# A change to a kernel

A Trainium2 kernel in Tile. Each change is traced through the code before it is run; then its result is given, and at the end why.

## The inputs

From the reference program:

~~~python
D_MODEL = 1024
BATCH = 1
SEQ = 1024
DEPTH = 1
N_HEADS = 8
N_KV_HEADS = 2
HEAD_DIM = 64
ATTN_WIDTH = N_HEADS * HEAD_DIM
CONV_CH = D_MODEL - ATTN_WIDTH
N_IDX_HEADS = 8
IDX_DIM = 64
TOPK_MAX = 256
CONV_K = 31
D_FF = 4 * D_MODEL
ROPE_THETA = 500000.0
Q_BLOCK = 128
EPS = 1e-6
SPLITS = (ATTN_WIDTH, N_KV_HEADS * HEAD_DIM, N_KV_HEADS * HEAD_DIM,
          N_IDX_HEADS * IDX_DIM, IDX_DIM, N_IDX_HEADS, 2 * CONV_CH)
D_IN = ATTN_WIDTH + 4 * N_KV_HEADS * HEAD_DIM // 2 + N_IDX_HEADS * IDX_DIM + IDX_DIM + N_IDX_HEADS + 2 * CONV_CH
kernel_name = "hybrid_dsa_conformer_adaln_layer"
_drawn_inputs = setup_inputs
def setup_inputs(seed: int = 0) -> dict:
    key = jax.random.key(seed)
    ks = jax.random.split(key, 20)
    f32 = jnp.float32
    nrm = lambda k, shp, s: jax.random.normal(k, shp, f32) * s
    x = jax.random.normal(ks[0], (BATCH, SEQ, D_MODEL), f32)
    c = jax.random.normal(ks[1], (BATCH, D_MODEL), f32)
    offset = jax.random.randint(ks[2], (BATCH, 1), 0, 1024, dtype=jnp.int32)
    positions = offset + jnp.arange(SEQ, dtype=jnp.int32)[None, :]
    return {
        "x": x,
        "c": c,
        "positions": positions,
        "w_ada": nrm(ks[3], (DEPTH, D_MODEL, 6 * D_MODEL), 0.5 * D_MODEL ** -0.5),
        "b_ada": nrm(ks[4], (DEPTH, 6 * D_MODEL), 0.01),
        "g_mix": 1.0 + nrm(ks[5], (DEPTH, D_MODEL), 0.02),
        "w_in": nrm(ks[6], (DEPTH, D_MODEL, D_IN), D_MODEL ** -0.5),
        "conv_w": nrm(ks[7], (DEPTH, CONV_K, CONV_CH), CONV_K ** -0.5),
        "conv_b": nrm(ks[8], (DEPTH, CONV_CH), 0.01),
        "conv_norm_g": 1.0 + nrm(ks[9], (DEPTH, CONV_CH), 0.02),
        "conv_norm_b": nrm(ks[10], (DEPTH, CONV_CH), 0.01),
        "w_out": nrm(ks[11], (DEPTH, D_MODEL, D_MODEL), D_MODEL ** -0.5),
        "g_mlp": 1.0 + nrm(ks[12], (DEPTH, D_MODEL), 0.02),
        "w_up": nrm(ks[13], (DEPTH, D_MODEL, D_FF), D_MODEL ** -0.5),
        "w_down": nrm(ks[14], (DEPTH, D_FF, D_MODEL), D_FF ** -0.5),
        "g_final": 1.0 + nrm(ks[15], (D_MODEL,), 0.02),
    }
def setup_inputs(seed=0):
    import zlib
    import numpy as np
    out = dict(_drawn_inputs(seed))
    spreads = {}
    factors = {'b_ada': 3.574,
     'g_mix': 8.0,
     'conv_b': 53.506,
     'conv_norm_g': 108.381,
     'conv_norm_b': 200.0,
     'g_mlp': 17.474,
     'g_final': 21.138}
    for name, (base, spread) in spreads.items():
        noise = np.random.default_rng([zlib.crc32(name.encode()), seed]).standard_normal(out[name].shape)
        drawn = base * np.exp(spread * noise) if base else spread * noise
        out[name] = __import__('jax').numpy.asarray(drawn.astype(out[name].dtype))
    for name, factor in factors.items():
        out[name] = (out[name] * factor).astype(out[name].dtype)
    return out
~~~

## The kernel

This version passes the check below. Parts that the changes do not touch are left out, as marked.

~~~python
from contextlib import ExitStack, contextmanager
from fractions import Fraction
import concourse.bass as bass
import concourse.tile as tile
from concourse import mybir
from concourse._compat import with_exitstack
from concourse.masks import make_identity
FT = mybir.dt.float32
FR = mybir.dt.float32r
BF = mybir.dt.bfloat16
I32 = mybir.dt.int32
U8 = mybir.dt.uint8
AF = mybir.ActivationFunctionType
OP = mybir.AluOpType
S = 1024
D = 1024
KD = D // 128
NB = S // 128
NH = 8
HD = 64
TOPK = 256
F_FF = 4096
CCH = 512
CK = 31
# ... lines 25 to 33 stand in the diff
def _part(value, bits):
    return Fraction(round(value * 2 ** bits), 2 ** bits)
C1 = _part(TWO_PI, 9)
C2 = _part(TWO_PI - C1, 21)
C3 = _part(TWO_PI - C1 - C2, 33)
# ... lines 39 to 41 left out
def layer(ctx, tc, x, c, positions, w_ada, b_ada, g_mix, w_in, conv_w, conv_b,
          conv_norm_g, conv_norm_b, w_out, g_mlp, w_up, w_down, g_final, out, dump=None):
    nc = tc.nc
    V, A, P, T, SP = nc.vector, nc.scalar, nc.gpsimd, nc.tensor, nc.sync
    x, positions = x[0], positions[0]
    w_ada, w_in, conv_w, w_out, w_up, w_down = (a[0] for a in (w_ada, w_in, conv_w, w_out, w_up, w_down))
    out = out[0]
    @contextmanager
    def prio(p):
        old = tc.cur_priority
        tc.cur_priority = p
        yield
        tc.cur_priority = old
    def dbg(name, ap):
        if dump and name in dump:
            SP.dma_start(dump[name], ap)
    const = ctx.enter_context(tc.tile_pool(name="const", bufs=1))
    wpool = ctx.enter_context(tc.tile_pool(name="wpool", bufs=1))
    big = ctx.enter_context(tc.tile_pool(name="big", bufs=1))
# ... lines 61 to 73 stand in the diff
        T.matmul(ps, ah, bh, start=first, stop=False)
        T.matmul(ps, ah, bl, start=False, stop=False)
        T.matmul(ps, al, bh, start=False, stop=last)
    def split_w(raw, n, lo_engine=None):
        hi = wpool.tile([128, 1024], FR, name="whi", bufs=4)
        lo = wpool.tile([128, 1024], FR, name="wlo", bufs=4)
        with prio(PR["feed"]):
            A.activation(hi[:, :n], raw[:, :n], AF.Copy)
            (lo_engine or P).tensor_tensor(lo[:, :n], raw[:, :n], hi[:, :n].bitcast(FT), op=OP.subtract)
        return hi, lo
    def load_w(srcs, nch, cols, lo_engine=None):
        raw = wpool.tile([128, 1024], FT, name="wraw", bufs=2)
        v = raw[:, :nch * cols].rearrange("p (k n) -> p k n", k=nch)
        o = 0
        for s, n in srcs:
            SP.dma_start(v[:, :, o:o + n], s)
            o += n
        hi, lo = split_w(raw, nch * cols, lo_engine)
        return (hi[:, :nch * cols].rearrange("p (k n) -> p k n", k=nch),
                lo[:, :nch * cols].rearrange("p (k n) -> p k n", k=nch))
    identr = const.tile([128, 128], FR, name="identr")
    ident = identr.bitcast(FT)
    ones = const.tile([128, 128], FT, name="ones")
    P.memset(ones, 1.0)
    vT = const.tile([128, 84], FT, name="vT")
    cwT = const.tile([128, 4, CK], FT, name="cwT")
# ... lines 100 to 108 left out
    cond = const.tile([128, 8], FT, name="cond")
    condb, bada, gmix, gmlp = vT[:, 0:8], vT[:, 8:56], vT[:, 56:64], vT[:, 64:72]
    convb, cng, cnb = vT[:, 72:76], vT[:, 76:80], vT[:, 80:84]
    def rsqrt(dst, ms, tmp, n):
        P.tensor_tensor(dst, ms, half_c[:, :n], op=OP.pow)
        V.tensor_tensor(tmp, ms, dst, op=OP.mult)
        V.tensor_tensor(tmp, tmp, dst, op=OP.mult)
        V.tensor_scalar(tmp, tmp, -0.5, 1.5, op0=OP.mult, op1=OP.add)
        V.tensor_tensor(dst, dst, tmp, op=OP.mult)
    q_d = dram.tile([S, 512], FT, name="q_d")
    qi_d = dram.tile([S, 512], FT, name="qi_d")
    x2_d = dram.tile([S, D], FT, name="x2_d")
    hT = {}
    with tc.tile_pool(name="start", bufs=1, reuse_waits="tile") as st:
# ... lines 123 to 159 left out
        V.tensor_scalar(mh, mh, 512.0, None, op0=OP.mult)
# ... lines 161 to 188 left out
        for g0 in (0, 4):
            col = slice(g0, g0 + 4)
            V.tensor_scalar(ms[:, col], ms[:, col], 1.0 / D, EPS, op0=OP.mult, op1=OP.add)
            rsqrt(rs[:, col], ms[:, col], tmp1[:, col], 4)
        for b in range(NB):
            V.tensor_scalar(xs[b], xs[b], rs[:, b:b + 1], None, op0=OP.mult)
            for q in range(2):
                t = tp_tile()
                for j in range(4):
                    k = 4 * q + j
                    T.transpose(t[:, j, :], xs[b][:, k * 128:(k + 1) * 128], ident)
                A.copy(xT[:, 4 * q:4 * q + 4, b * 128:(b + 1) * 128], t)
        accs = [st.tile([128, D], FT, name="acc", bufs=2) for _ in range(2)]
        for k in range(KD):
            for part in range(2):
                wa = st.tile([128, D], FT, name="wa", bufs=4)
                SP.dma_start(wa, w_ada[k * 128:(k + 1) * 128, part * D:(part + 1) * D])
                if k:
                    V.scalar_tensor_tensor(accs[part], wa, cond[:, k:k + 1], accs[part], op0=OP.mult, op1=OP.add)
                else:
                    V.tensor_scalar(accs[part], wa, cond[:, 0:1], None, op0=OP.mult)
        pa = mm_tile(16)
        for j in range(16):
            T.matmul(pa[:, j:j + 1], accs[j // 8][:, (j % 8) * 128:(j % 8 + 1) * 128], ones[:, 0:1],
                     start=True, stop=True)
        V.tensor_tensor(modT[:, 0:16], pa[:, 0:16], bada[:, 0:16], op=OP.add)
        sh1 = modT[:, 0:8]
# ... lines 216 to 222 stand in the diff
            for hf in range(2):
                hi, lo = hT[hf]
                A.activation(hi[:, k, :], xk[:, hf * 512:(hf + 1) * 512], AF.Copy)
                (V if (k + hf) % 2 == 0 else P).tensor_tensor(
                    lo[:, k, :], xk[:, hf * 512:(hf + 1) * 512], hi[:, k, :].bitcast(FT), op=OP.subtract)
        for k in range(KD):
            dbg("hT", xT[:, k, :]) if k == 0 else None
# ... lines 230 to 246 stand in the diff
            for i in range(gn):
                mm3(ps[i], hblk(g0 + i, k, 0), hblk(g0 + i, k, 1), *pieces[k], k == 0, k == KD - 1)
        for i in range(gn):
            tc.cur_priority = PR["evac"]
            kt = kk[(g0 + i) // 4][:, (g0 + i) % 4, :]
            A.copy(kt[:, 0:128], ps[i][:, 0:128])
            V.tensor_copy(vv[:, g0 + i, :], ps[i][:, 128:256])
            A.copy(kt[:, 128:192], ps[i][:, 256:320])
            V.tensor_scalar(wi[:, g0 + i, :], ps[i][:, 320:328], float(NH ** -0.5), None, op0=OP.mult)
    def rope(v3, b0, nb, heads, ta, tb_):
        n16 = v3
        n = max(nb, heads)
        cb, sb = (t[:, b0:b0 + nb, None, :].to_broadcast([128, n, 2, 8]) for t in (cs, sn))
        for dst, tab in ((ta, cb), (tb_, sb)):
            V.tensor_tensor(dst.rearrange("p h (u j) -> p h u j", u=2), n16.rearrange("p h (u j) -> p h u j", u=2),
                            tab, op=OP.mult)
        V.tensor_tensor(n16[:, :, 0:8], ta[:, :, 0:8], tb_[:, :, 8:16], op=OP.subtract)
        V.tensor_tensor(n16[:, :, 8:16], ta[:, :, 8:16], tb_[:, :, 0:8], op=OP.add)
# ... lines 265 to 272 stand in the diff
            src = kt[:, :, None, col:col + 64].to_broadcast([128, 4, 2, 64])
            nh = at.tile([128, 4, 2, 64], FR, name="nh", tag="pt", bufs=4)
            nl = at.tile([128, 4, 2, 64], FR, name="nl", tag="pt", bufs=4)
            V.tensor_copy(nh, src)
            V.tensor_tensor(nl, src, nh.bitcast(FT), op=OP.subtract)
            for n, dst in ((nh, hi), (nl, lo)):
                t = tp_tile(FR)
                for i in range(4):
                    T.transpose(t[:, i, :], n[:, i, :, :], identr)
# ... lines 282 to 289 stand in the diff
        A.activation(qs[:, :nh, 0, :], v, AF.Copy)
        V.tensor_tensor(qs[:, :nh, 1, :], v, qs[:, :nh, 0, :].bitcast(FT), op=OP.subtract)
        qT = []
        for h0 in range(0, nh, 4):
            t = tp_tile(FR)
            for i in range(4):
                T.transpose(t[:, i, :], qs[:, h0 + i, :, :], identr)
            qq = at.tile([128, 4, 128], FR, name="qT", bufs=3)
            (A.copy if h0 == 0 else V.tensor_copy)(qq, t.bitcast(FT))
            qT += [qq[:, i, :] for i in range(4)]
        return qT
    def spans(n):
# ... lines 302 to 310 stand in the diff
            else:
                V.tensor_scalar(acc, wa, cond[:, 0:1], None, op0=OP.mult)
        return acc
    def ada_row(part, dst, acc):
        SP.dma_start(dst, bcast_row(b_ada, part * D, D))
        for s in range(2):
            ps = psum.tile([128, 512], FT, name="po")
            T.matmul(ps, ones, acc[:, s * 512:(s + 1) * 512], start=True, stop=True)
            V.tensor_tensor(dst[:, s * 512:(s + 1) * 512], ps, dst[:, s * 512:(s + 1) * 512], op=OP.add)
    def ada_col(part, dst):
        acc = ada_part(part)
        ps = psum.tile([128, 8], FT, name="po")
        for k in range(KD):
            T.matmul(ps[:, k:k + 1], acc[:, k * 128:(k + 1) * 128], ones[:, 0:1], start=True, stop=True)
        V.tensor_tensor(dst, ps, bada[:, part * 8:part * 8 + 8], op=OP.add)
    sh2, a2 = modT[:, 16:24], modT[:, 24:32]
    gt1 = at.tile([128, D], FT, name="gt1")
    ada_row(2, gt1, ada_part(2))
# ... lines 329 to 337 stand in the diff
            w = []
            for k0 in (0, 4):
                h, l = load_w([(win(c0 + 256 * g, 256, k0, 4), 256)], 4, 256)
                w += [(h[:, i, :], l[:, i, :]) for i in range(4)]
            for b in blocks:
                ps = mm_tile(256)
                for k in range(KD):
                    mm3(ps, hblk(b, k, 0), hblk(b, k, 1), *w[k], k == 0, k == KD - 1)
                with prio(PR["evac"]):
                    qe = at.tile([128, 256], FT, name="qe", bufs=2)
                    A.copy(qe, ps)
                    rope(qe.rearrange("p (h d) -> p h d", d=64)[:, :, 0:16], b, 1, 4, *rtmp(4))
                    SP.dma_start(dst[b * 128:(b + 1) * 128, 256 * g:256 * g + 256], qe)
    def load_heads(src, b):
        qn = at.tile([128, 512], FT, name="qn", bufs=2)
# ... lines 353 to 359 stand in the diff
                ps = mc_tile(n)
                T.matmul(ps, qT[h], kih[:, s0:s0 + n], start=True, stop=False)
                T.matmul(ps, qT[h], kil[:, s0:s0 + n], start=False, stop=True)
                rl = at.tile([128, 512], FT, name="rl", tag="pt", bufs=4)[:, :n]
                A.activation(rl, ps, AF.Relu, scale=0.125)
                sc = score[b][:, s0:s0 + n]
                if h == 0:
                    V.tensor_scalar(sc, rl, wi[:, b, h:h + 1], None, op0=OP.mult)
                else:
                    V.scalar_tensor_tensor(sc, rl, wi[:, b, h:h + 1], sc, op0=OP.mult, op1=OP.add)
        d = score[b][:, b * 128:(b + 1) * 128]
# ... lines 371 to 412 stand in the diff
    def search(bs):
        n = len(bs)
# ... lines 415 to 421 stand in the diff
        V.tensor_scalar(bits[:, cols], flag[:, cols], -(1 << 30), None, op0=OP.bitwise_xor)
        for bit in range(30, -1, -1):
# ... lines 424 to 430 stand in the diff
                V.scalar_tensor_tensor(bits[:, col], bits[:, col], (1 << (bit - 1)) if bit else 0, flag[:, col],
# ... lines 432 to 438 stand in the diff
            V.tensor_scalar(thr, bits[:, col].bitcast(FT), -1.0, None, op0=OP.mult)
            e = at.tile([128, S], BF, name="e", tag="pt", bufs=4)[:, :L]
            count(b, thr, OP.is_gt, cnt, e)
            V.tensor_scalar(cnt[:, col], cnt[:, col], float(TOPK), 5.9604652e-08, op0=OP.is_ge, op1=OP.mult)
            V.tensor_scalar(thr2[:, col], thr, -1.0, None, op0=OP.mult)
            V.tensor_tensor(thr2[:, col], thr2[:, col], thr, op=OP.max)
            V.scalar_tensor_tensor(thr, thr2[:, col], cnt[:, col], thr, op0=OP.mult, op1=OP.add)
            count(b, thr, OP.is_gt, cnt, e)
            V.tensor_scalar(cnt[:, col], cnt[:, col], -1.0, float(TOPK), op0=OP.mult, op1=OP.add)
            r = at.tile([128, S], FT, name="r", tag="qs", bufs=1)[:, :L]
            V.tensor_scalar(e, score[b], thr, None, op0=OP.is_equal)
# ... lines 450 to 468 stand in the diff
                ps = mc_tile(n)
                T.matmul(ps, qT[h], kh[:, s0:s0 + n], start=True, stop=False)
                T.matmul(ps, qT[h], kl[:, s0:s0 + n], start=False, stop=True)
                V.tensor_tensor_reduce(sb[:, s0:s0 + n], ps, bias[b][:, s0:s0 + n], 1.0, NEG, op0=OP.add,
                                       op1=OP.max, accum_out=mx[:, i:i + 1])
            if len(sp) == 2:
                V.tensor_tensor(mx[:, 0:1], mx[:, 0:1], mx[:, 1:2], op=OP.max)
            V.tensor_scalar(mx[:, 2:3], mx[:, 0:1], -0.125, None, op0=OP.mult)
            A.activation(sb, sb, AF.Exp, bias=mx[:, 2:3], scale=0.125, accum_out=rsum[:, h:h + 1])
            for i0 in range(0, b + 1, 4):
                ni = min(4, b + 1 - i0)
                t = tp_tile()
                for i in range(ni):
                    T.transpose(t[:, i, :], sb[:, (i0 + i) * 128:(i0 + i + 1) * 128], ident)
                pt = at.tile([128, 4, 128], FT, name="pt", tag="pt", bufs=4)
                A.copy(pt[:, :ni, :], t[:, :ni, :])
                for i in range(ni):
                    T.matmul(po[:, h * 64:(h + 1) * 64], pt[:, i, :],
                             vv[:, i0 + i, 64 * (h // 4):64 * (h // 4) + 64],
                             start=(i0 + i == 0), stop=(i0 + i == b))
        rinv = at.tile([128, 8], FT, name="rinv", bufs=2)
        V.reciprocal(rinv, rsum)
        o = at.tile([128, 512], FT, name="o", tag="qn", bufs=2)
        V.tensor_tensor(o.rearrange("p (h d) -> p h d", d=64), po.rearrange("p (h d) -> p h d", d=64),
                        rinv[:, :, None].to_broadcast([128, 8, 64]), op=OP.mult)
        dbg(f"o{b}", o)
        t = tp_tile()
        for i in range(4):
            T.transpose(t[:, i, :], o[:, i * 128:(i + 1) * 128], ident)
        put(mix[b // 4], slice(0, 4), b, t)
    def put(pair, ks_, b, t):
        hi, lo = pair
        cols = slice((b % 4) * 128, (b % 4 + 1) * 128)
# ... lines 502 to 508 stand in the diff
        st6 = at.tile([128, 6], FT, name="st6", bufs=2)
        mv = at.tile([128, 4], FT, name="mv", bufs=2)
        V.bn_stats(st6, t.rearrange("p a b -> p (a b)"))
        V.bn_aggr(mv[:, 0:2], st6)
        V.tensor_scalar(mv[:, 1:2], mv[:, 1:2], EPS, None, op0=OP.add)
        rsqrt(mv[:, 2:3], mv[:, 1:2], mv[:, 3:4], 1)
        yn = at.tile([128, 4, 128], FT, name="yn", tag="qn", bufs=2)
        V.tensor_scalar(yn, t, mv[:, 0:1], mv[:, 2:3], op0=OP.subtract, op1=OP.mult)
        t = tp_tile()
        ys = at.tile([128, 4, 128], FT, name="ys", tag="pt", bufs=4)
        for j in range(4):
# ... lines 520 to 556 stand in the diff
            for k0 in (0, 4):
                h, l = load_w([(w_out[k0 * 128:(k0 + 4) * 128, n0 * 256:(n0 + 1) * 256]
                                .rearrange("(k p) n -> p k n", p=128), 256)], 4, 256)
                w += [(h[:, i, :], l[:, i, :]) for i in range(4)]
            cols = slice(n0 * 256, (n0 + 1) * 256)
            for b in range(4):
                ps = mm_tile(256)
                for k in range(KD):
                    mm3(ps, mh_[:, k, b * 128:(b + 1) * 128], ml_[:, k, b * 128:(b + 1) * 128], *w[k],
                        k == 0, k == KD - 1)
                with prio(PR["evac"]):
# ... lines 568 to 577 stand in the diff
            q4 = at.tile([128, 4], FT, name="q4", bufs=2)
            A.activation(jk, x2[b], AF.Square, accum_out=q4[:, 0:1])
# ... lines 580 to 618 stand in the diff
            h, l = load_w([(w_up[k0 * 128:(k0 + 4) * 128, f0:f0 + 256].rearrange("(k p) n -> p k n", p=128), 256)],
                          4, 256)
# ... lines 621 to 668 stand in the diff
    import numpy as _np
    import concourse.bacc as _bacc
    from concourse.bass_utils import run_bass_kernel_spmd as _run
    nc = _bacc.Bacc("TRN2", target_bir_lowering=False, num_devices=1)
# ... lines 673 to 677 left out
    args.append(nc.dram_tensor("out_0_dram", (1, S, D), FT, kind="ExternalOutput").ap())
# ... lines 679 to 682 left out
~~~

## The check

Each version is built for the chip and then run in the instruction-level simulator with its race detector on. The run must end, and the outputs must be finite and agree with the reference within bounds. A version can fail by a data race, a semaphore race, a deadlock, NaN or inf, wrong values, a read of memory that it has not written, or a refusal by the build. The simulator fills memory that was never written with NaN and refuses most reads of bytes that still belong to an earlier tile. Tile gives a tile its slot at its first write; tiles of one tag take their slots in the order in which the code first writes them, while other ready work may be reordered; a deadlock over slots is found when the kernel is built. The race detector takes semaphore waits and drains, with what follows from them, as order. Queue order serves between TensorE's matmuls and transposes, except in the row-tile case below; on another engine it does not order a compute instruction's write after an earlier compute instruction's read, whatever the distance. It also counts as data races, when nothing orders them, two engines on one PSUM bank and 32-partition quadrant, reads included; two matmuls from different row tiles of one tiling mode into one bank and quadrant; and two Pool instructions in which different Q7 cores both read or both write the same 16 partitions, the cores being counted from each operand's start partition. A wait on an engine's compute instruction covers its earlier compute instructions. Most reads of SBUF or PSUM bytes last written under another tensor's name are refused, padding included.

## Change 1, to the kernel above

~~~diff
--- before.py
+++ after.py
@@ -25,9 +25,10 @@
 EPS = 1e-6
 NEG = -3.0e38
 EXCL = -1.0e30
+G0 = 8
 PR = {"feed": 20_000, "evac": 30_000, "k": 100_000, "qi": 120_000, "ada": 130_000, "idx": 200_000,
       "small": 150_000, "sign": 210_000, "select": 220_000, "att": 300_000, "q": 400_000, "glu": 350_000,
-      "norm": 500_000, "out": 600_000, "res": 550_000, "conv": 800_000, "mlp": 1_000_000}
+      "norm": 500_000, "out": 600_000, "res": 550_000, "conv0": 340_000, "conv": 800_000, "mlp": 1_000_000}
 MAGIC = 12582912.0
 TWO_PI = Fraction(6283185307179586476925286766559005768394338798750211641949889184615632812572417997,
                   10 ** 81)
@@ -61,13 +62,13 @@
     dram = ctx.enter_context(tc.tile_pool(name="dram", bufs=1, space=bass.MemoryType.DRAM))
     psum = ctx.enter_context(tc.tile_pool(name="psum", bufs=1, space=bass.MemoryType.PSUM))
     def mm_tile(n=512):
-        return psum.tile([128, n], FT, name="mm", bufs=3)
+        return psum.tile([128, n], FT, name="mm", bufs=2)
     def mc_tile(n=512):
-        return psum.tile([128, n], FT, name="mc", bufs=2)
+        return psum.tile([128, n], FT, name="mc", bufs=3)
     def tp_tile(dt=FT):
         return psum.tile([128, 4, 128], dt, name="tp", bufs=2)
-    def half_tile():
-        return big.tile([128, 8, 512], FR, name="half", bufs=4)
+    def half_tile(slot):
+        return big.tile([128, 8, 512], FR, name="half", tag="half" + slot, bufs=1)
     def bcast_row(src, off, n):
         return bass.AP(tensor=src.tensor, offset=src.offset + off, ap=[[0, 128], [1, n]])
     def mm3(ps, ah, al, bh, bl, first, last):
@@ -216,7 +217,7 @@
         a1 = modT[:, 8:16]
         V.scalar_tensor_tensor(a1, a1, 1.0, gmix, op0=OP.add, op1=OP.mult)
         for hf in range(2):
-            hT[hf] = (half_tile(), half_tile())
+            hT[hf] = (half_tile("AC"[hf]), half_tile("BD"[hf]))
         for k in range(KD):
             xk = xT[:, k, :]
             V.tensor_scalar(xk, xk, a1[:, k:k + 1], sh1[:, k:k + 1], op0=OP.mult, op1=OP.add)
@@ -230,17 +231,19 @@
     def hblk(b, k, s):
         return hT[b // 4][s][:, k, (b % 4) * 128:(b % 4 + 1) * 128]
     att = ctx.enter_context(ExitStack())
-    at = att.enter_context(tc.tile_pool(name="att", bufs=1, reuse_waits="tile"))
+    at = att.enter_context(tc.tile_pool(name="att", bufs=1, side="right", reuse_waits="tile"))
+    early = ctx.enter_context(ExitStack())
+    el = early.enter_context(tc.tile_pool(name="early", bufs=1, side="left", reuse_waits="tile"))
     def win(c0, n, k0, nk):
         return w_in[k0 * 128:(k0 + nk) * 128, c0:c0 + n].rearrange("(k p) n -> p k n", p=128)
-    kk = [at.tile([128, 4, 192], FT, name="kk", tag="gy", bufs=6) for _ in range(2)]
+    kk = [el.tile([128, 4, 192], FT, name="kk", tag="gy", bufs=6) for _ in range(2)]
     vv = at.tile([128, NB, 128], FT, name="vv")
     wi = at.tile([128, NB, 8], FT, name="wi", bufs=1)
     pieces = []
     for k0, nk in ((0, 3), (3, 3), (6, 2)):
         h, l = load_w([(win(512, 256, k0, nk), 256), (win(1280, 72, k0, nk), 72)], nk, 328, V if k0 < 6 else P)
         pieces += [(h[:, i, :], l[:, i, :]) for i in range(nk)]
-    for g0, gn in ((0, 3), (3, 3), (6, 2)):
+    for g0, gn in ((0, 2), (2, 2), (4, 2), (6, 2)):
         tc.cur_priority = PR["k"] + 100 * g0
         ps = [mm_tile(328) for _ in range(gn)]
         for k in range(KD):
@@ -265,8 +268,8 @@
     def rtmp(n):
         return (at.tile([128, 8, 16], FT, name="ra", bufs=1)[:, :n, :],
                 at.tile([128, 8, 16], FT, name="rb", bufs=1)[:, :n, :])
-    def stack_keys(col, tag, bufs):
-        hi, lo = (at.tile([128, S], FR, name="keys", tag=tag, bufs=bufs) for _ in range(2))
+    def stack_keys(pool, col, tag, bufs):
+        hi, lo = (pool.tile([128, S], FR, name="keys", tag=tag, bufs=bufs) for _ in range(2))
         for g0 in (0, 4):
             kt = kk[g0 // 4]
             rope(kt[:, :, col:col + 16], g0, 4, 1, *rtmp(4))
@@ -282,8 +285,8 @@
                 A.copy(dst[:, g0 * 128:(g0 + 4) * 128], t.bitcast(FT).rearrange("p a b -> p (a b)"))
         return hi, lo
     tc.cur_priority = PR["k"] + 2000
-    kih, kil = stack_keys(128, "gy", 6)
-    ks = [stack_keys(64 * g, "ks", 4) for g in range(2)]
+    kih, kil = stack_keys(el, 128, "gy", 6)
+    ks = [stack_keys(at, 64 * g, "ks", 4) for g in range(2)]
     def split_heads(src, nh):
         qs = at.tile([128, 8, 2, 64], FR, name="qs", bufs=1)
         v = src.rearrange("p (h d) -> p h d", d=64)
@@ -302,9 +305,9 @@
         return [(0, n)] if n <= 512 else [(0, n // 2), (n // 2, n // 2)]
     def ada_part(part):
         tc.cur_priority = PR["ada"] + 100 * part
-        acc = at.tile([128, D], FT, name="acc", tag="gy", bufs=6)
+        acc = el.tile([128, D], FT, name="acc", tag="gy", bufs=6)
         for k in range(KD):
-            wa = at.tile([128, D], FT, name="wa", tag="sb", bufs=3)
+            wa = at.tile([128, D], FT, name="wa", tag="sb", bufs=2)
             SP.dma_start(wa, w_ada[k * 128:(k + 1) * 128, part * D:(part + 1) * D])
             if k:
                 V.scalar_tensor_tensor(acc, wa, cond[:, k:k + 1], acc, op0=OP.mult, op1=OP.add)
@@ -329,9 +332,9 @@
     ada_col(3, sh2)
     ada_col(4, a2)
     V.scalar_tensor_tensor(a2, a2, 1.0, gmlp, op0=OP.add, op1=OP.mult)
-    order = [7, 6, 5, 4, 3, 2]
-    score = {b: at.tile([128, S], FT, name="sb", bufs=3)[:, :(b + 1) * 128] if b > 5 else
-             at.tile([128, (b + 1) * 128], FT, name=f"score{b}") for b in order}
+    order = [3, 2, 7, 6, 5, 4]
+    srank = {b: i for i, b in enumerate(order)}
+    score = {b: (at if b > 3 else el).tile([128, (b + 1) * 128], FT, name=f"score{b}") for b in order}
     def proj_heads(c0, blocks, dst, pr):
         tc.cur_priority = pr
         for g in range(2):
@@ -353,7 +356,7 @@
         SP.dma_start(qn, src[b * 128:(b + 1) * 128, :])
         return split_heads(qn, 8)
     def index_scores(b):
-        tc.cur_priority = PR["idx"] + 1000 * (7 - b)
+        tc.cur_priority = PR["idx"] + 1000 * srank[b]
         qT = load_heads(qi_d, b)
         for h in range(NH):
             for s0, n in spans((b + 1) * 128):
@@ -371,42 +374,41 @@
         P.affine_select(d, d, pattern=[[-1, 128]], compare_op=OP.is_ge, fill=NEG, base=0, channel_multiplier=1)
         dbg(f"score{b}", score[b])
     ych, glus = {}, {}
-    def glu_chunk(j):
-        tc.cur_priority = PR["glu"] + 1000 * j
+    def glu_chunk(j, hf):
+        tc.cur_priority = PR["glu"] + 1000 * (j + 4 * hf)
         w = []
         for k0 in (0, 4):
             h, l = load_w([(win(1352 + 128 * j, 128, k0, 4), 128), (win(1864 + 128 * j, 128, k0, 4), 128)], 4, 256)
             w += [(h[:, i, :], l[:, i, :]) for i in range(4)]
-        gl = at.tile([128, CK - 1 + S], FT, name="glu", tag="gy", bufs=6)
-        glus[j] = gl
-        P.memset(gl[:, 0:CK - 1], 0.0)
-        for hf in range(2):
-            ph, pl = hT[hf]
-            pa, pg = mm_tile(), mm_tile()
-            for o, p in ((128, pg), (0, pa)):
-                for k in range(KD):
-                    h, l = w[k]
-                    mm3(p, h[:, o:o + 128], l[:, o:o + 128], ph[:, k, :], pl[:, k, :], k == 0, k == KD - 1)
-            gh = gl[:, CK - 1 + hf * 512:CK - 1 + (hf + 1) * 512]
-            with prio(PR["evac"]):
-                A.activation(gh, pg, AF.Sigmoid)
-                V.tensor_tensor(gh, pa, gh, op=OP.mult)
-    def conv_chunk(j):
-        tc.cur_priority = PR["conv"] + 1000 * j
-        y = at.tile([128, S], FT, name="y", tag="gy", bufs=6)
-        ych[j] = y
-        gl = glus[j]
-        V.tensor_scalar(y, gl[:, 0:S], cwT[:, j, 0:1], convb[:, j:j + 1], op0=OP.mult, op1=OP.add)
+        if hf == 0:
+            glus[j] = el.tile([128, CK - 1 + S], FT, name="glu", tag="gy", bufs=6)
+            P.memset(glus[j][:, 0:CK - 1], 0.0)
+        ph, pl = hT[hf]
+        pa, pg = mm_tile(), mm_tile()
+        for o, p in ((128, pg), (0, pa)):
+            for k in range(KD):
+                h, l = w[k]
+                mm3(p, h[:, o:o + 128], l[:, o:o + 128], ph[:, k, :], pl[:, k, :], k == 0, k == KD - 1)
+        gh = glus[j][:, CK - 1 + hf * 512:CK - 1 + (hf + 1) * 512]
+        with prio(PR["evac"]):
+            A.activation(gh, pg, AF.Sigmoid)
+            V.tensor_tensor(gh, pa, gh, op=OP.mult)
+    def conv_chunk(j, hf):
+        tc.cur_priority = PR["conv" if hf else "conv0"] + 1000 * j
+        if hf == 0:
+            ych[j] = el.tile([128, S], FT, name="y", tag="gy", bufs=6)
+        y = ych[j][:, hf * 512:(hf + 1) * 512]
+        gl = glus[j][:, hf * 512:hf * 512 + 512 + CK - 1]
+        V.tensor_scalar(y, gl[:, 0:512], cwT[:, j, 0:1], convb[:, j:j + 1], op0=OP.mult, op1=OP.add)
         for tap in range(1, CK):
-            V.scalar_tensor_tensor(y, gl[:, tap:tap + S], cwT[:, j, tap:tap + 1], y, op0=OP.mult, op1=OP.add)
-        dbg(f"y{j}", y)
+            V.scalar_tensor_tensor(y, gl[:, tap:tap + 512], cwT[:, j, tap:tap + 1], y, op0=OP.mult, op1=OP.add)
     bias = {0: caus[:, 128:256], 1: caus}
     bits = const.tile([128, 8], I32, name="bits")
     flag = const.tile([128, 8], I32, name="flag")
     cnt = const.tile([128, 8], FT, name="cnt")
     thrs = const.tile([128, 8], FT, name="thrs")
     thr2 = const.tile([128, 8], FT, name="thr2")
-    wide = {b: at.tile([128, (b + 1) * 128], BF, name=f"bias{b}") for b in (7, 6)}
+    sj = at.tile([128, S], U8, name="sj")
     def count(b, thr, op, dst, jk):
         jk = jk[:, :(b + 1) * 128]
         V.tensor_scalar(jk, score[b], thr, 0.0, op0=op, op1=OP.add, accum_out=dst[:, b:b + 1])
@@ -415,7 +417,6 @@
         c0 = bs[-1]
         cols = slice(c0, c0 + n)
         tc.cur_priority = PR["small"]
-        sj = wide[7].bitcast(U8) if bs[0] == 7 else at.tile([128, (bs[0] + 1) * 128], U8, name=f"sj{c0}")
         for b in bs:
             count(b, 0.0, OP.is_ge, cnt, sj)
         V.tensor_scalar(flag[:, cols], cnt[:, cols], float(TOPK), -1.0, op0=OP.is_lt, op1=OP.mult)
@@ -424,7 +425,7 @@
             for b in bs:
                 L = (b + 1) * 128
                 col = slice(b, b + 1)
-                with prio(PR["sign"] + 1000 * (7 - b)):
+                with prio(PR["sign"] + 1000 * srank[b]):
                     A.activation(sj[:, :L], score[b], AF.Sign, bias=bits[:, col].bitcast(FT), accum_out=cnt[:, col])
                 V.tensor_scalar(flag[:, col], cnt[:, col], float(2 * TOPK - 1 - L), float(1 << bit),
                                 op0=OP.is_lt, op1=OP.mult)
@@ -432,7 +433,7 @@
                                        op0=OP.bitwise_xor, op1=OP.bitwise_xor)
     def select(bs):
         for b in bs:
-            tc.cur_priority = PR["select"] + 1000 * (7 - b)
+            tc.cur_priority = PR["select"] + 1000 * srank[b]
             L = (b + 1) * 128
             col = slice(b, b + 1)
             thr = thrs[:, col]
@@ -450,19 +451,20 @@
             V.tensor_tensor_scan(r, e, e, 0.0, op0=OP.add, op1=OP.bypass)
             V.scalar_tensor_tensor(e, r, cnt[:, col], e, op0=OP.is_gt, op1=OP.mult)
             V.scalar_tensor_tensor(e, score[b], thr, e, op0=OP.is_lt, op1=OP.add)
-            bt = wide[b] if b > 5 else score[b].bitcast(BF)[:, :L]
+            bt = score[b].bitcast(BF)[:, :L]
             V.tensor_scalar(bt, e, EXCL, None, op0=OP.mult)
             bias[b] = bt
     mix = {}
+    arank = {0: 0, 1: 1, 2: 2, 3: 3, 7: 4, 6: 5, 5: 6, 4: 7}
     def attention(b):
         L = (b + 1) * 128
-        tc.cur_priority = PR["att"] + 2000 * (7 - b)
+        tc.cur_priority = PR["att"] + 2000 * arank[b]
         qT = load_heads(q_d, b)
         po = psum.tile([128, 512], FT, name="po")
         rsum = at.tile([128, 8], FT, name="rsum", bufs=2)
         for h in range(NH):
             kh, kl = ks[h // 4]
-            sb = at.tile([128, S], FT, name="sb", bufs=3)[:, :L]
+            sb = at.tile([128, S], FT, name="sb", bufs=2)[:, :L]
             mx = at.tile([128, 4], FT, name="mx", bufs=3)
             sp = spans(L)
             for i, (s0, n) in enumerate(sp):
@@ -502,7 +504,7 @@
         A.copy(hi[:, ks_, cols], t)
         V.tensor_tensor(lo[:, ks_, cols], t, hi[:, ks_, cols].bitcast(FT), op=OP.subtract)
     def conv_norm(b):
-        tc.cur_priority = PR["norm"] + 1000 * (7 - b)
+        tc.cur_priority = PR["norm"] + 1000 * b
         t = tp_tile()
         for j in range(4):
             T.transpose(t[:, j, :], ych[j][:, b * 128:(b + 1) * 128], ident)
@@ -520,37 +522,17 @@
             T.transpose(t[:, j, :], yn[:, j, :], ident)
             A.activation(ys[:, j, :], t[:, j, :], AF.Silu, bias=cnb[:, j:j + 1], scale=cng[:, j:j + 1])
         put(mix[b // 4], slice(4, 8), b, ys)
-    proj_heads(768, order, qi_d, PR["qi"])
-    for b in order:
-        index_scores(b)
-    for bs in ([7, 6], [5, 4], [3, 2]):
-        search(bs)
-    glu_chunk(0)
-    glu_chunk(1)
-    proj_heads(0, [7, 6, 5, 4, 3, 2, 1, 0], q_d, PR["q"])
-    glu_chunk(2)
-    conv_chunk(0)
-    glu_chunk(3)
-    conv_chunk(1)
-    select([7, 6])
-    mix[1] = (half_tile(), half_tile())
-    attention(7)
-    attention(6)
-    select([5, 4])
-    attention(5)
-    attention(4)
-    conv_chunk(2)
-    conv_chunk(3)
-    mix[0] = (half_tile(), half_tile())
-    for b in (7, 6, 5, 4, 3, 2, 1, 0):
-        conv_norm(b)
     h2T = {}
     def out_proj(hf):
-        tc.cur_priority = PR["out"] - 10000 * hf
+        tc.cur_priority = PR["out"] + 10000 * hf
         mh_, ml_ = mix[hf]
-        x2 = {}
+        if hf == 0:
+            x2t = big.tile([128, 4, D], FT, name="x2", tag="halfC", bufs=1)
+            x2 = {b: x2t[:, b, :] for b in range(4)}
+        else:
+            x2 = {b: at.tile([128, D], FT, name="x2", tag=t, bufs=n)
+                  for b, (t, n) in enumerate((("score7", 1), ("sb", 2), ("sb", 2), ("qs", 1)))}
         for b in range(4):
-            x2[b] = at.tile([128, D], FT, name="x2", tag="gy", bufs=6)
             SP.dma_start(x2[b], x[(4 * hf + b) * 128:(4 * hf + b + 1) * 128, :])
         for n0 in range(4):
             w = []
@@ -568,10 +550,10 @@
                     tm = at.tile([128, 256], FT, name="tm2", tag="qe", bufs=2)
                     V.tensor_tensor(tm, ps, gt1[:, cols], op=OP.mult)
                     P.tensor_tensor(x2[b][:, cols], x2[b][:, cols], tm, op=OP.add)
-        h2T[hf] = (half_tile(), half_tile())
+        h2T[hf] = (half_tile("DB"[hf]), half_tile("AC"[hf]))
         for b in range(4):
             bb = 4 * hf + b
-            tc.cur_priority = PR["res"] - 20000 * hf + 1000 * b
+            tc.cur_priority = PR["res"] + 20000 * hf + 1000 * b
             SP.dma_start(x2_d[bb * 128:(bb + 1) * 128, :], x2[b])
             dbg(f"x2{bb}", x2[b])
             jk = at.tile([128, S], BF, name="jk", tag="pt", bufs=4)
@@ -580,39 +562,18 @@
             V.tensor_scalar(q4[:, 1:2], q4[:, 0:1], 1.0 / D, EPS, op0=OP.mult, op1=OP.add)
             rsqrt(q4[:, 2:3], q4[:, 1:2], q4[:, 3:4], 1)
             V.tensor_scalar(x2[b], x2[b], q4[:, 2:3], None, op0=OP.mult)
-            for q in range(2):
-                t = tp_tile()
-                hr = at.tile([128, 4, 128], FT, name="hr", tag="pt", bufs=4)
-                for j in range(4):
-                    k = 4 * q + j
-                    T.transpose(t[:, j, :], x2[b][:, k * 128:(k + 1) * 128], ident)
-                    A.activation(hr[:, j, :], t[:, j, :], AF.Identity, bias=sh2[:, k:k + 1],
-                                 scale=a2[:, k:k + 1])
-                put(h2T[hf], slice(4 * q, 4 * q + 4), bb, hr)
-    select([3, 2])
-    out_proj(1)
-    for b in (3, 2, 1, 0):
-        attention(b)
-    out_proj(0)
-    att.close()
-    tc.cur_priority = PR["mlp"]
-    ml_ = ctx.enter_context(tc.tile_pool(name="mlp", bufs=1, reuse_waits="tile"))
-    gfin = ml_.tile([128, D], FT, name="gfin")
-    SP.dma_start(gfin, bcast_row(g_final, 0, D))
-    acc = {b: ml_.tile([128, D], FT, name=f"acc{b}") for b in range(NB)}
-    gt2 = ml_.tile([128, D], FT, name="gt2")
-    def gate2():
-        acc2 = ml_.tile([128, D], FT, name="g2acc")
+        tc.cur_priority = PR["res"] + 20000 * hf + 5000
+        hi, lo = h2T[hf]
         for k in range(KD):
-            wa = ml_.tile([128, D], FT, name="wa", tag="xr", bufs=2)
-            SP.dma_start(wa, w_ada[k * 128:(k + 1) * 128, 5 * D:6 * D])
-            if k:
-                V.scalar_tensor_tensor(acc2, wa, cond[:, k:k + 1], acc2, op0=OP.mult, op1=OP.add)
-            else:
-                V.tensor_scalar(acc2, wa, cond[:, 0:1], None, op0=OP.mult)
-        ada_row(5, gt2, acc2)
-    NG = F_FF // 256
-    for fg in range(NG):
+            t = tp_tile()
+            for b in range(4):
+                T.transpose(t[:, b, :], x2[b][:, k * 128:(k + 1) * 128], ident)
+            hr = at.tile([128, 512], FT, name="hr", tag="pt", bufs=4)
+            A.activation(hr, t.rearrange("p a b -> p (a b)"), AF.Identity, bias=sh2[:, k:k + 1], scale=a2[:, k:k + 1])
+            A.copy(hi[:, k, :], hr)
+            V.tensor_tensor(lo[:, k, :], hr, hi[:, k, :].bitcast(FT), op=OP.subtract)
+    acc = {}
+    def mlp_group(pool, fg, halves, first, bufs, up_ps, down_ps):
         f0 = fg * 256
         w = []
         for k0 in (0, 4):
@@ -621,48 +582,118 @@
             w += [(h[:, i, :], l[:, i, :]) for i in range(4)]
         uh, ul, wd = {}, {}, {}
         for fc in range(2):
-            uh[fc] = ml_.tile([128, S], FR, name="uh", bufs=3)
-            ul[fc] = ml_.tile([128, S], FR, name="ul", bufs=3)
-            for hf in (1, 0):
+            for hf in halves:
+                uh[fc, hf] = pool.tile([128, 512], FR, name="uh", bufs=bufs)
+                ul[fc, hf] = pool.tile([128, 512], FR, name="ul", bufs=bufs)
                 hh, hl = h2T[hf]
-                ps = mc_tile()
+                ps = up_ps()
                 for k in range(KD):
                     wh, wl = w[k]
                     mm3(ps, wh[:, fc * 128:(fc + 1) * 128], wl[:, fc * 128:(fc + 1) * 128], hh[:, k, :], hl[:, k, :],
                         k == 0, k == KD - 1)
-                rl = ml_.tile([128, 512], FT, name="rl", bufs=2)
+                rl = pool.tile([128, 512], FT, name="rl", bufs=2)
                 A.activation(rl, ps, AF.Relu)
                 V.tensor_tensor(rl, rl, rl, op=OP.mult)
-                cols = slice(hf * 512, (hf + 1) * 512)
-                A.copy(uh[fc][:, cols], rl)
-                V.tensor_tensor(ul[fc][:, cols], rl, uh[fc][:, cols].bitcast(FT), op=OP.subtract)
+                A.copy(uh[fc, hf], rl)
+                V.tensor_tensor(ul[fc, hf], rl, uh[fc, hf].bitcast(FT), op=OP.subtract)
         for fc in range(2):
             h, l = load_w([(w_down[f0 + fc * 128:f0 + (fc + 1) * 128, None, :], 1024)], 1, 1024)
             wd[fc] = (h[:, 0, :], l[:, 0, :])
-        if fg == 3:
+        for hf in halves:
+            for b in range(4 * hf, 4 * hf + 4):
+                for s in range(2):
+                    ps = down_ps(s)
+                    cols = slice(s * 512, (s + 1) * 512)
+                    for fc in range(2):
+                        r = slice((b % 4) * 128, (b % 4 + 1) * 128)
+                        mm3(ps, uh[fc, hf][:, r], ul[fc, hf][:, r], wd[fc][0][:, cols], wd[fc][1][:, cols],
+                            fc == 0, fc == 1)
+                    if b // 4 in first:
+                        A.copy(acc[b][:, cols], ps)
+                    else:
+                        V.tensor_tensor(acc[b][:, cols], ps, acc[b][:, cols], op=OP.add)
+                yield b
+    proj_heads(768, order, qi_d, PR["qi"])
+    for b in order:
+        index_scores(b)
+    for bs in ([3, 2], [7, 6], [5, 4]):
+        search(bs)
+    proj_heads(0, [0, 1, 2, 3, 4, 5, 6, 7], q_d, PR["q"])
+    for j in range(4):
+        glu_chunk(j, 0)
+    conv_chunk(0, 0)
+    conv_chunk(1, 0)
+    for j in range(4):
+        glu_chunk(j, 1)
+    for hf, j in ((1, 0), (0, 2), (1, 1), (0, 3), (1, 2), (1, 3)):
+        conv_chunk(j, hf)
+    select([3, 2])
+    mix[0] = (half_tile("A"), half_tile("B"))
+    for b in range(4):
+        attention(b)
+    for b in range(4):
+        conv_norm(b)
+    out_proj(0)
+    select([7, 6])
+    mix[1] = (half_tile("B"), half_tile("C"))
+    attention(7)
+    for b in range(4, 8):
+        conv_norm(b)
+    attention(6)
+    select([5, 4])
+    attention(5)
+    attention(4)
+    early.close()
+    NG = F_FF // 256
+    tc.cur_priority = PR["mlp"]
+    m0 = ctx.enter_context(tc.tile_pool(name="mlp0", bufs=1, side="left", reuse_waits="tile"))
+    for b in range(4):
+        acc[b] = m0.tile([128, D], FT, name=f"acc{b}")
+    for fg in range(G0):
+        for _ in mlp_group(m0, fg, (0,), (0,) if fg == 0 else (), 2, mm_tile, lambda s: mm_tile()):
+            pass
+    out_proj(1)
+    att.close()
+    tc.cur_priority = PR["mlp"]
+    m1 = ctx.enter_context(tc.tile_pool(name="mlp1", bufs=1, side="right", reuse_waits="tile"))
+    gfin = m1.tile([128, D], FT, name="gfin")
+    SP.dma_start(gfin, bcast_row(g_final, 0, D))
+    gt2 = m1.tile([128, D], FT, name="gt2")
+    for b in range(4, 8):
+        acc[b] = m1.tile([128, D], FT, name=f"acc{b}")
+    def gate2():
+        acc2 = m1.tile([128, D], FT, name="g2acc")
+        for k in range(KD):
+            wa = m1.tile([128, D], FT, name="wa", tag="xr", bufs=2)
+            SP.dma_start(wa, w_ada[k * 128:(k + 1) * 128, 5 * D:6 * D])
+            if k:
+                V.scalar_tensor_tensor(acc2, wa, cond[:, k:k + 1], acc2, op0=OP.mult, op1=OP.add)
+            else:
+                V.tensor_scalar(acc2, wa, cond[:, 0:1], None, op0=OP.mult)
+        ada_row(5, gt2, acc2)
+    def finish(b):
+        xr = m1.tile([128, D], FT, name="xr", bufs=2)
+        SP.dma_start(xr, x2_d[b * 128:(b + 1) * 128, :])
+        V.tensor_tensor(acc[b], acc[b], gt2, op=OP.mult)
+        V.tensor_tensor(acc[b], acc[b], xr, op=OP.add)
+        q4 = m1.tile([128, 4], FT, name="q4", bufs=2)
+        A.activation(xr, acc[b], AF.Square, accum_out=q4[:, 0:1])
+        V.tensor_scalar(q4[:, 1:2], q4[:, 0:1], 1.0 / D, EPS, op0=OP.mult, op1=OP.add)
+        rsqrt(q4[:, 2:3], q4[:, 1:2], q4[:, 3:4], 1)
+        V.scalar_tensor_tensor(acc[b], acc[b], q4[:, 2:3], gfin, op0=OP.mult, op1=OP.mult)
+        SP.dma_start(out[b * 128:(b + 1) * 128, :], acc[b])
+    def down_tile(s):
+        return mm_tile() if s else tp_tile().rearrange("p a b -> p (a b)")
+    plan = [(fg, (0, 1)) for fg in range(G0, NG)] + [(fg, (1,)) for fg in range(G0)]
+    left = {0: NG - G0, 1: NG}
+    for i, (fg, halves) in enumerate(plan):
+        for hf in halves:
+            left[hf] -= 1
+        if i == 2:
             gate2()
-        for b in (4, 5, 6, 7, 0, 1, 2, 3):
-            for s in range(2):
-                ps = mm_tile()
-                cols = slice(s * 512, (s + 1) * 512)
-                for fc in range(2):
-                    r = slice(b * 128, (b + 1) * 128)
-                    mm3(ps, uh[fc][:, r], ul[fc][:, r], wd[fc][0][:, cols], wd[fc][1][:, cols], fc == 0, fc == 1)
-                if fg == 0:
-                    A.copy(acc[b][:, cols], ps)
-                else:
-                    V.tensor_tensor(acc[b][:, cols], ps, acc[b][:, cols], op=OP.add)
-            if fg == NG - 1:
-                xr = ml_.tile([128, D], FT, name="xr", bufs=2)
-                SP.dma_start(xr, x2_d[b * 128:(b + 1) * 128, :])
-                V.tensor_tensor(acc[b], acc[b], gt2, op=OP.mult)
-                V.tensor_tensor(acc[b], acc[b], xr, op=OP.add)
-                q4 = ml_.tile([128, 4], FT, name="q4", bufs=2)
-                A.activation(xr, acc[b], AF.Square, accum_out=q4[:, 0:1])
-                V.tensor_scalar(q4[:, 1:2], q4[:, 0:1], 1.0 / D, EPS, op0=OP.mult, op1=OP.add)
-                rsqrt(q4[:, 2:3], q4[:, 1:2], q4[:, 3:4], 1)
-                V.scalar_tensor_tensor(acc[b], acc[b], q4[:, 2:3], gfin, op0=OP.mult, op1=OP.mult)
-                SP.dma_start(out[b * 128:(b + 1) * 128, :], acc[b])
+        for b in mlp_group(m1, fg, halves, (1,) if i == 0 else (), 6, mc_tile, down_tile):
+            if left[b // 4] == 0:
+                finish(b)
 _INS = ["x", "c", "positions", "w_ada", "b_ada", "g_mix", "w_in", "conv_w", "conv_b", "conv_norm_g",
         "conv_norm_b", "w_out", "g_mlp", "w_up", "w_down", "g_final"]
 def kernel(**inputs):
~~~

### Trace

1. Hunks in order.
   - Constants: `G0 = 8`, and a `conv0` priority.
   - PSUM: `mm` goes 3 to 2 and `mc` 2 to 3. `half` splits into tags halfA to halfD, one buffer each.
   - `hT` takes A,B and C,D.
   - Pools: `at` on the right, new `el` on the left. `kk`, index keys, `acc`, `glu`, `y`, score3 and score2 move to `el`. `sb` goes 3 to 2.
   - K projection in groups of two.
   - `glu_chunk` and `conv_chunk` are split by half. One `sj` serves all searches, and `bt` is always in the score.
   - `out_proj` puts x2 in halfC or in score7/sb/sb/qs, and transposes per k.
   - The MLP becomes a generator over pools `m0` and `m1`, in a new order of phases.

2. PSUM banks. mm 2 + mc 3 + tp 2 + po 1 = 8, the count that the Trainium skill's PSUM page gives per partition. Most `mm` tiles held at once in printed code: K groups `((0, 2), (2, 2), (4, 2), (6, 2))` hold two, and glu's `pa, pg` hold two. Groups cover blocks 0 to 7 once: the first writes kk[0][:,0..1], the third kk[1][:,0..1], the last kk[1][:,2..3]. The left-out start lines may call `mm_tile`; only `pa = mm_tile(16)` is visible. `down_tile` takes `tp` for s=0, [128,4,128] fp32 = 2048 bytes viewed as 512 columns, one bank; s=1 takes `mm`. Neither is held across trips.

3. Can the four half tags be met in code order?
   - A: hT0 hi, mix0 hi, h2T0 lo (`"AC"[0]`).
   - B: hT0 lo, mix0 lo, mix1 hi, h2T1 hi (`"DB"[1]`).
   - C: hT1 hi, x2t, mix1 lo, h2T1 lo.
   - D: hT1 lo, h2T0 hi.

   The hT readers end with `glu_chunk(j, 0)` and `glu_chunk(j, 1)`, both before `attention(0)` first writes mix0 and before `out_proj(0)` loads x2t. mix0's last reads are the out-projection matmuls, before h2T0 is written. x2t's last reads are the transposes in `out_proj(0)`, before `attention(7)` puts into mix1. mix1's last reads are matmuls of `out_proj(1)`, before h2T1. h2T0 (D, A) is never displaced. Each tag has one live tile at a time.

4. Tag `gy` in `el`, six slots. First writes: kk0, kk1, kih, kil, acc(2), acc(3), acc(4), glu0 to glu3, y0, y1, y2, y3. acc(4) is the seventh: kk0 and kk1 ended in `stack_keys(at, ...)`. The index keys end with `index_scores`, before glu. Then glu0 to glu3 plus y0 and y1 hold exactly six. y2 needs a slot; the loop `((1, 0), (0, 2), (1, 1), ...)` runs `conv_chunk(0, 1)` first, the last reader of glu0. Next y2; then `conv_chunk(1, 1)` frees glu1, and y3 follows. Had the tuples been read as (j, hf), y1 would be rewritten, but the header is `for hf, j` and the call is `conv_chunk(j, hf)`. No seventh tile is live.

5. Does the first conv half read unwritten glu columns? Half 0 views `gl = glus[j][:, 0:542]`; tap 30 reads 30:542. The memset writes 0:30, and glu half 0 writes 30:542. Half 1 views 512:1054; its first 30 columns come from half 0 and the rest from `glu_chunk(j, 1)`, which precedes it. y[:, 0:512] feeds `conv_norm(0..3)`, y[:, 512:1024] feeds 4 to 7. Every column has a writer under its own name.

6. Other `at` tags.
   - `sb` with two: `wa`, attention's `sb`, then x2[1] and x2[2] of `out_proj(1)`, both live, and no `sb` tile afterwards.
   - `qs`: x2[3] follows all `split_heads` and all `r`.
   - `score7`: x2[0] follows `attention(7)`, the last reader of bias[7], which now lies in score7.
   - `pt` with four: the e of `select([7, 6])` comes after the hr of `out_proj(0)` in code order, so its better priority only waits.

   As program order never needs more slots than exist, the earliest unscheduled instruction can always go; a slot cycle does not form.

7. Shared `sj`. V's `count` and ACT's Sign write [128,L] of a [128,1024] U8 tile; nobody reads it. ACT-to-V overwrites across searches are ordinary tile dependencies, for which Tile emits waits. The accumulators are per-column in `cnt`, and columns are 2:4, 6:8, 4:6. The cost is serialization only.

8. `bt = score[b].bitcast(BF)[:, :L]` for 7 and 6. The last read of score[b] is the `is_lt` into e; the write of bt follows from e alone. Reads in attention use the same tile's name. For b=3,2 the tile is in `el`, and their attentions precede `early.close()`. So do `conv_norm(4..7)`, the last reads of y.

9. Space, since the total is tight. New `at`: vv 4096, wi 256, ks 16384, pt 8192, ra and rb 1024, qs 4096, qT 6144, sb 8192, gt1 4096, qe 2048, qn 4096, scores 13312, sj 1024 = 72960. `el`: gy 25344 + 3584 = 28928. Sum 101888. Old: the same common items, with gy 25344, sb 12288, scores 5 to 2 9216, wide 3840, two sj 1280 = 102400. Smaller by 512; small tiles are unchanged and `big` still holds four 16384-byte slots. `m0`: acc 16384, uh 4096, ul 4096, rl 4096 = 28672, below `el`. `m1`: gfin and gt2 8192, acc 16384, uh and ul 24576, rl 4096, xr 8192, g2acc 4096, q4 about 64 = 65600, below `at`. Each side closes last-opened first.

10. New transposition in `out_proj`. For k=0, t[:, b, :] is the transpose of x2[b][:, 0:128]: features on partitions, block b's tokens in columns b*128 onward. hr is 512 columns with scale a2[:,k] and bias sh2[:,k], going to hi[:, k, :]. That is the layout `hh[:, k, :]` and `r` expect. x2 goes to x2_d before the in-place scale, so the residual stays unnormalized.

11. MLP plan. `m0`: fg 0 copies acc[0..3], fg 1 to 7 add. `m1`: i=0 is fg 8 with halves (0,1) and `first=(1,)`: acc[4..7] copied, acc[0..3] added. i=7 (fg 15): left[0]=0, left[1]=8, so only 0 to 3 finish. i=8 to 15 cover fg 0 to 7 for half 1; at i=15 left[1]=0 and 4 to 7 finish. Each half gets 16 groups. gt2 is ready from i=2. uh lives: 2 of 2 in `m0`, 4 of 6 in `m1`. whi: two up and two down, four of four. The generator yields b after both column halves are added.

12. Operands. Pool touches only SBUF, as in the memset of glu, and in the x2 add with all operands at partition 0. Each VectorE op has at most one PSUM input (`ps` with SBUF acc). Matmul outputs fit a bank. `ada_row` in `gate2` uses only psum and m1 tiles, not the closed pools.

13. Weighing. No fault came out. The riskiest new access is x2t in halfC between hT1 and mix1, closed by `glu_chunk(j, 1)` preceding `out_proj(0)` and by its transposes preceding `attention(7)`. What remains is the unseen start code's use of `mm`, and the `side` argument, on which the Trainium skill does not say. The forecast is a pass.

Verdict before the run: it passes the check (chance of passing: 86 in 100).

### Result

The version passed the check.

## Why change 1 passed

A near version read memory that it had not written, or went out of bounds:

~~~text
RuntimeError: Attempt to read data for sbuf tensor acc4_8499 (id: 1012) accessed memory that's potentially conflicting with
  - keys_731 (line 272, id: 85)
  - keys_778 (line 272, id: 96)
~~~

From that version to this one:

~~~diff
--- before.py
+++ after.py
@@ -609,5 +609,5 @@
                         mm3(ps, uh[fc, hf][:, r], ul[fc, hf][:, r], wd[fc][0][:, cols], wd[fc][1][:, cols],
                             fc == 0, fc == 1)
-                    if first:
+                    if b // 4 in first:
                         A.copy(acc[b][:, cols], ps)
                     else:
@@ -651,5 +651,5 @@
         acc[b] = m0.tile([128, D], FT, name=f"acc{b}")
     for fg in range(G0):
-        for _ in mlp_group(m0, fg, (0,), fg == 0, 2, mm_tile, lambda s: mm_tile()):
+        for _ in mlp_group(m0, fg, (0,), (0,) if fg == 0 else (), 2, mm_tile, lambda s: mm_tile()):
             pass
     out_proj(1)
@@ -692,5 +692,5 @@
         if i == 2:
             gate2()
-        for b in mlp_group(m1, fg, halves, False, 6, mc_tile, down_tile):
+        for b in mlp_group(m1, fg, halves, (1,) if i == 0 else (), 6, mc_tile, down_tile):
             if left[b // 4] == 0:
                 finish(b)
~~~

The place where the near version broke is the first access to `acc[4]` to `acc[7]`. They are tiles of `m1`, opened after `att.close()`, so their bytes earlier belonged to `at` tiles. Half 1 is first processed at i=0 of `plan`, which is `(8, (0, 1))`. There `first` is `(1,)`, so `if b // 4 in first:` sends blocks 4 to 7 to `A.copy(acc[b][:, cols], ps)`, while blocks 0 to 3, already holding groups 0 to 7 from `m0`, are added to. In `m0`, `(0,) if fg == 0 else ()` makes group 0 the copy for half 0.

The near version passed `False` in the `m1` loop and tested `if first:`. Block 4's first access was then `V.tensor_tensor(acc[b][:, cols], ps, acc[b][:, cols], op=OP.add)`, a read before any write. The message names that read: tensor `acc4_8499` over bytes last written as `keys_731` and `keys_778`. Those are `keys` tiles; likely the `ks` ones from `stack_keys(at, ...)`, since `m1` and `at` are both on the right side.

The deciding rule, that most reads of SBUF or PSUM bytes last written under another tensor's name are refused, comes from the stated check, and the message shows it for this read.

On a chip. No chip run of this version is shown, and a pass in the simulator leaves that open.

The trace in hindsight. The forecast was right. Step 11 decided it: it traced `first=(1,)` at i=0, "acc[4..7] copied, acc[0..3] added", and 16 groups per half, which recounts correctly (8 + 8 for half 0, 8 + 8 for half 1). Step 13 ranked x2t in halfC as the riskiest access instead; the near version broke at acc4. One clause of step 12 is inexact: `ada_row` in `gate2` also reads `ones`, a `const` tile, but that pool stays open, so the step's conclusion stands. The result settles the open doubts of step 13, the `side` argument and the left-out start code's use of `mm`, for the build and simulator only. Step 2 rested partly on left-out start lines, and step 9 assumed unseen small tiles unchanged.

To carry over. When an accumulation loop is split over phases and halves, check for each accumulator that its first trip copies, not adds, especially when its pool reuses bytes of a closed one.
